# A change to a kernel

A Trainium2 kernel in raw Bass. Each change is traced through the code before it is run; then its result is given, and at the end why.

## The inputs

From the reference program:

~~~python
D_MODEL = 1024
BATCH = 1
SEQ = 256
DEPTH = 2
N_MIXERS = 2
N_HEADS = 16
HEAD_DIM = D_MODEL // N_HEADS
BLOCK_Q = 128
POOL_WINDOWS = (2, 4, 8, 16)
N_POOL_GROUPS = len(POOL_WINDOWS)
POOL_GROUP = D_MODEL // N_POOL_GROUPS
D_FF = 2816
PLE_DIM = 256
EPS = 1e-6
CHUNK = 64
Q_BLOCK = 128
ROPE_THETA = 10000.0
LN_EPS = 1e-5
RMS_EPS = 1e-6
DN_ALPHA = (2 * DEPTH) ** 0.25
DN_BETA = (8 * DEPTH) ** -0.25
N_MLA = (DEPTH + 1) // 2
N_DSA = DEPTH // 2
MLA_HEADS = 8
MLA_NOPE = 128
MLA_ROPE = 64
MLA_V = 128
MLA_Q_RANK = 384
MLA_KV_RANK = 256
MLA_IN = MLA_Q_RANK + MLA_KV_RANK + MLA_ROPE
DSA_HEADS = 8
DSA_HEAD_DIM = D_MODEL // DSA_HEADS
IDX_HEADS = 8
IDX_DIM = 64
DSA_TOPK_MAX = 256
DSA_HD = DSA_HEADS * DSA_HEAD_DIM
DSA_IN = 3 * DSA_HD + IDX_HEADS * IDX_DIM + IDX_DIM + IDX_HEADS
PEER_HEADS = 8
PEER_NKEYS = 128
PEER_EXPERTS = PEER_NKEYS * PEER_NKEYS
PEER_QDIM = 256
PEER_TOPK = 16
PEER_TOK_BLOCK = 128
_drawn_inputs = setup_inputs
def setup_inputs(seed=0):
    out = dict(first_inputs(seed))
    for name, value in second_inputs(seed + 1).items():
        if name != "x":
            out[name + "_2"] = value
    return out
def setup_inputs(seed=0):
    import zlib
    import numpy as np
    out = dict(_drawn_inputs(seed))
    spreads = {}
    factors = {'q_norm': 3.008,
     'k_norm': 3.19,
     'norm_ple': 3.528,
     'mla_q_norm_2': 8.0,
     'mla_kv_norm_2': 8.0}
    for name, (base, spread) in spreads.items():
        noise = np.random.default_rng([zlib.crc32(name.encode()), seed]).standard_normal(out[name].shape)
        drawn = base * np.exp(spread * noise) if base else spread * noise
        out[name] = __import__('jax').numpy.asarray(drawn.astype(out[name].dtype))
    for name, factor in factors.items():
        out[name] = (out[name] * factor).astype(out[name].dtype)
    return out
~~~

## The kernel

This version passes the check below. Parts that the changes do not touch are left out, as marked.

~~~python
import numpy as np
from contextlib import ExitStack, contextmanager
import concourse.bass as bass
from concourse import mybir
F32 = mybir.dt.float32
F32R = mybir.dt.float32r
U32 = mybir.dt.uint32
ALU = mybir.AluOpType
ACT = mybir.ActivationFunctionType
AX_X = mybir.AxisListType.X
P = 128
D = 1024
T = 256
TB = T // P
KD = D // P
DEPTH = 2
# ... lines 17 to 20 left out
EPS, LN_EPS = 1e-6, 1e-5
# ... lines 22 to 29 left out
RAW, SPLIT = 6, 4
# ... lines 31 to 33 left out
TURN = 12
RING = 6
# ... lines 36 to 42 stand in the diff
A_TMP, A_SOFT, A_LN = 22528, 24064, 25600
A_STICKC = 27136
A_FFN = 24576
A_XN, A_SQ = 28672, 30720
# ... lines 47 to 69 left out
POOL_HOT, ACT_HOT = 2, 2
# ... lines 71 to 74 left out
class Tally:
    def __init__(self, eng, start=()):
        self.eng, self.at, self.step, self.i = eng, dict(start), {}, None
    def value(self, sem):
        v = self.at.get(sem.name, 0)
        return v if self.i is None else v + self.step.get(sem.name, 0) * self.i
    def after(self, sem, n=1):
        self.at[sem.name] = self.at.get(sem.name, 0) + n
        return self.value(sem)
    skip = after
# ... lines 85 to 87 left out
        self.step = {s.name: n for s, n in steps}
# ... lines 89 to 95 left out
        self.i, self.step = None, {}
def program(nc, stream, x_in_dram, consts, stickc, poolc, scalec, ropec, lnc, subkeys, out):
    with ExitStack() as ctx:
# ... lines 99 to 107 left out
        act_hi = in_place("act_hi", [P, KD, T], hots_at)
        act_lo = in_place("act_lo", [P, KD, T], hots_at + 4 * KD * T)
# ... lines 110 to 118 left out
        cst = sb("cst", [P, N_CONST])
        zero = sb("zero", [1, P], F32R)
        small = sb("small", [P, 96])
# ... lines 122 to 126 left out
        ps = ctx.enter_context(nc.psum_tensor("ps", [P, 8, 512], F32))
        landed = [sem(f"landed{s}") for s in range(RAW)]
        hi_done = sem("hi_done")
        lo_done = sem("lo_done")
        unit_used = sem("unit_used")
        x_in, consts_in, stick_in, pool_in, rope_in, ln_in, subkeys_in = (
            sem(n) for n in ("x_in", "consts_in", "stick_in", "pool_in", "rope_in", "ln_in", "subkeys_in"))
        act_step = sem("act_step")
        dve_step = sem("dve_step")
        pool_step = sem("pool_step")
        pool_past = sem("pool_past")
        x_ready = sem("x_ready")
        stat_ready = sem("stat_ready")
        mean_ready = sem("mean_ready")
        var_ready = sem("var_ready")
        rstd_ready = sem("rstd_ready")
        rows_ready = sem("rows_ready")
        turned = sem("turned")
        turned_hi = sem("turned_hi")
        act_ready = sem("act_ready")
# ... lines 147 to 188 left out
        ident = cst[:, IDENT:IDENT + P]
        iota = cst[:, IOTA:IOTA + P]
        def area(at, n):
            return arena[:, at:at + n]
        def tok(at, n):
            return area(at, TB * n).rearrange("p (b n) -> p b n", b=TB)
        def blk(at, n, w=T):
# ... lines 196 to 202 stand in the diff
        keep = arena[:, :].rearrange("p (c t) -> p c t", t=T)
        stay, logw = blk(A_STAY, HEADS, PAIR), blk(A_LOGW, HEADS, PAIR)
        sigma = tok(A_Q, D)
        ln_g, ln_b = pad[:, 0:D], pad[:, D:2 * D]
        N_PAIRS = HEADS // 2
        near = pad[:, 0:HOT * ACT_HOT * NK].rearrange("p (s n) -> p s n", n=NK)
# ... lines 209 to 214 stand in the diff
                for s in range(RAW):
                    sp.wait_ge(unit_used, i * RAW + (s - RAW + 1))
                    sp.dma_start(raw[:, s, :], stream[i * RAW + s]).then_inc(landed[s], 16)
            sp.wait_ge(x_ready, TB * (4 * DEPTH + 2 * DEPTH))
            sp.dma_start(out.rearrange("(b p) d -> p b d", b=TB), x[:, :, :]).then_inc(out_done, 16)
            sp.wait_ge(out_done, 16)
# ... lines 221 to 233 stand in the diff
                m = area(A_STICKC, PAIR).unsqueeze(1).broadcast_to([P, 2, PAIR])
                soft = blk(A_SOFT, 4, PAIR)
                for p in range(N_PAIRS):
                    pool.wait_ge(soft_done, t.after(soft_done))
                    pool.tensor_tensor(stay[:, 2 * p:2 * p + 2, :], soft[:, 2 * (p % 2):2 * (p % 2) + 2, :], m,
                                       ALU.mult).then_inc(stay_ready, 1)
                for p in range(N_PAIRS):
                    pool.wait_ge(w_exp, t.after(w_exp))
# ... lines 242 to 264 stand in the diff
                pool.dma_start(area(at, ROPE_COLS), ropec).then_inc(rope_in, 16)
# ... lines 266 to 272 stand in the diff
                def one_hots(q, s):
                    first = small[:, 80 + 4 * s:80 + 4 * s + POOL_HOT]
                    pool.tensor_copy(first, hot[:, 0, bass.ds(q * 4, POOL_HOT)]).then_inc(pool_step, 1)
                    pool.wait_ge(pool_step, t.after(pool_step))
                    pool.sem_inc(pool_past, 1)
                    for j in range(POOL_HOT):
                        ins = pool.tensor_scalar(first_hot[:, s, j, :], iota, first[:, j:j + 1], None, ALU.is_equal)
# ... lines 280 to 284 left out
                        pool.wait_ge(gates_done, t.after(gates_done))
                        one_hots(n * HOT + (HOT + s), s)
# ... lines 287 to 308 stand in the diff
                    units[0] += 1
                    act.wait_ge(landed[u % RAW], t.after(landed[u % RAW], 16))
                    free = t.after(unit_used)
                    if u >= SPLIT:
                        act.wait_ge(unit_used, free)
                    act.activation(w_hi[:, u % SPLIT, :], raw[:, u % RAW, :], ACT.Copy).then_inc(hi_done, 1)
            def unit_steps(n):
                return [(landed[s], 16 * n // RAW) for s in range(RAW)] + [(unit_used, n)]
# ... lines 317 to 327 stand in the diff
                    if gain is None:
                        ins = act.activation(act_hi[:, 2 * b:2 * b + 2, :], ps[:, 4 + b, :], ACT.Copy)
                    else:
                        for k in (2 * b, 2 * b + 1):
# ... lines 332 to 337 stand in the diff
                    act.activation(dst[:, 512 * n:512 * n + 512], ps[:, b, :], ACT.Copy,
                                   scale=gain).then_inc(turned_kept, 1)
            def product_done():
                act.wait_ge(unit_used, t.value(unit_used))
            def keep_acc(dst, s, n=D, func=ACT.Copy):
                product_done()
# ... lines 344 to 351 stand in the diff
                    act.wait_ge(unit_used, t.value(unit_used) + units_after)
                    act.activation(silu[:, s, :], ps[:, 4 + s, 0:T], ACT.Silu).then_inc(silu_done, 1)
                    split()
                    act.wait_ge(h_ready, t.after(h_ready))
                    act.activation(h_hi[:, s, :], prod[:, s, :], ACT.Copy).then_inc(h_hi_ready, 1)
                    split(2)
                chunk(0, 2)
                with t.loop(5, [(h_ready, 4)] + unit_steps(12)):
                    for j in range(4):
                        chunk((j + 1) % 2)
                chunk(1)
            def stick_breaking():
                tmp, ln = blk(A_TMP, 4, PAIR), blk(A_LN, 4, PAIR)
                for p in range(N_PAIRS):
# ... lines 366 to 372 left out
                    act.activation(ln[:, 2 * (p % 2):2 * (p % 2) + 2, :], m, ACT.Ln,
                                   bias=cst[:, ONE:ONE + 1]).then_inc(ln_done, 1)
# ... lines 375 to 382 left out
            def heads_high(k, bank):
                act.wait_ge(o_done, t.after(o_done))
                act.activation(act_hi[:, k, :], ps[:, bank, 0:T], ACT.Copy).then_inc(o_hi, 1)
            def attention(sm_at, pt_at):
                sm, pT = blk(sm_at, H2, PAIR), blk(pt_at, H2, PAIR)
                for n in range(H2 + 2):
                    if n < H2:
                        act.wait_ge(max_ready, t.after(max_ready))
                        for b, (lo, hi) in enumerate(((0, P), (P, PAIR))):
                            ins = act.activation(sm[:, n, lo:hi], sm[:, n, lo:hi], ACT.Exp,
                                                 bias=stats[:, 2 * n + b:2 * n + b + 1],
                                                 accum_out=stats[:, 16 + 2 * n + b:17 + 2 * n + b])
                        ins.then_inc(e_done, 1)
                    if 1 <= n <= H2:
                        act.wait_ge(p_turned, t.after(p_turned))
                        act.activation(pT[:, n - 1, :], ps[:, 4 + (n - 1) % 2, 0:PAIR], ACT.Copy).then_inc(p_kept, 1)
                    if n >= 2:
                        heads_high(n - 2, 6 + n % 2)
            def layer_norm():
                for b in range(TB):
                    act.wait_ge(mean_ready, t.after(mean_ready))
# ... lines 404 to 413 stand in the diff
                    split(KD)
                    keep_acc(q_tok, 0)
# ... lines 416 to 419 left out
                    keep_turned(area(A_QT, 2048), range(4, 8), cst[:, QG:QG + 1])
                    keep_turned(area(A_KT, 2048), range(4), cst[:, KG:KG + 1])
                    stick_breaking()
                    split(KD)
                else:
# ... lines 425 to 440 stand in the diff
                    product_done()
                    for b in range(TB):
                        ins = act.activation(c_tok[:, b, :], acc(0, 704)[:, b, :], ACT.Copy)
                    ins.then_inc(acc_kept, 1)
                    act.wait_ge(acc_kept, KEPT_MLA)
                    for c, (lo, hi) in enumerate(((0, Q_RANK), (Q_RANK, Q_RANK + KV_RANK))):
                        for b in range(TB):
                            ins = act.activation(sq[:, b, lo:hi], c_tok[:, b, lo:hi], ACT.Square,
                                                 accum_out=small[:, 8 + 2 * c + b:9 + 2 * c + b])
                    ins.then_inc(stat_ready, 1)
                    for b in range(3):
                        act.wait_ge(turned, t.after(turned))
# ... lines 453 to 457 left out
                        ins.then_inc(turned_hi, 1)
# ... lines 459 to 477 left out
                else:
# ... lines 479 to 487 left out
                    act.wait_ge(turned, t.after(turned))
                    act.activation(area(S_KIT, T), ps[:, 2, 0:T], ACT.Copy).then_inc(turned_kept, 1)
                    keep_turned(area(A_QT, 2048), range(4, 8))
                    keep_turned(area(A_KT, 2048), range(4))
                    relu = blk(S_RELU, 2, PAIR)
# ... lines 493 to 496 left out
                        act.activation(relu[:, h % 2, :], ps[:, 4 + h % 4, 0:PAIR], ACT.Relu).then_inc(relu_done, 1)
                    t.skip(relu_used, 2)
# ... lines 499 to 506 stand in the diff
                    split()
                for r in range(8):
                    act.wait_ge(scores_done, t.after(scores_done))
                    act.activation(area(E_S + 512 * r, 512), ps[:, 4 + r % 4, :], ACT.Copy).then_inc(work_kept, 1)
                def activate(c, j):
                    act.wait_ge(unit_used, t.value(unit_used) + 1)
# ... lines 513 to 525 left out
                act.wait_ge(turned, t.after(turned))
                act.activation(hot[:, 0:2, :].rearrange("p a t -> p (a t)"), ps[:, 4, :], ACT.Copy).then_inc(hot_ready, 1)
                act.wait_ge(turned, t.after(turned))
                act.activation(hot[:, 2, :], ps[:, 5, 0:T], ACT.Copy).then_inc(hot_ready, 1)
                act.activation(hot[:, 3, :], ps[:, 5, 0:T], ACT.Copy, scale=-1.0).then_inc(hot_ready, 1)
                act.wait_ge(hot_ready, t.after(hot_ready, 3))
                def one_hots(q, s):
                    for j in range(ACT_HOT):
                        d = near[:, ACT_HOT * s + j, :]
                        ins = act.activation(d, iota, ACT.Abs, bias=hot[:, 1, bass.ds(q * 4 + (4 - ACT_HOT + j), 1)],
                                             scale=-1.0)
                    step(ins)
                    for j in range(ACT_HOT):
                        at = q * 4 + (4 - ACT_HOT + j)
                        ins = act.activation(second_hot[:, s, 4 - ACT_HOT + j, :], near[:, ACT_HOT * s + j, :], ACT.Relu,
                                             bias=hot[:, 2, bass.ds(at, 1)], scale=hot[:, 3, bass.ds(at, 1)])
# ... lines 542 to 550 left out
                def chunk_high(c, j):
                    act.activation(act_hi[:, j, :], keep[:, bass.ds(c, 1), :].rearrange("p a t -> p (a t)"),
                                   ACT.Copy).then_inc(eh_hi, 1)
# ... lines 554 to 565 left out
        def _(dve):
            t = Tally(dve)
            units = [0]
            def step(ins):
                ins.then_inc(dve_step, 1)
                dve.wait_ge(dve_step, t.after(dve_step))
            def split(n=1):
                for _ in range(n):
                    u = units[0]
                    units[0] += 1
# ... lines 576 to 588 stand in the diff
                    if gain is None:
                        ins = dve.tensor_tensor(act_lo[:, 2 * b:2 * b + 2, :].rearrange("p k t -> p (k t)"),
                                                ps[:, 4 + b, :],
                                                act_hi[:, 2 * b:2 * b + 2, :].rearrange("p k t -> p (k t)").bitcast(F32),
                                                ALU.subtract)
                    else:
                        for k in (2 * b, 2 * b + 1):
                            ins = low_with_gain(k, ps[:, 4 + b, (k % 2) * T:(k % 2) * T + T], gain)
                    ins.then_inc(act_ready, 1)
# ... lines 598 to 611 stand in the diff
                    split()
# ... lines 613 to 625 stand in the diff
            def head_norm(rows, scale, eps):
                dve.wait_ge(acc_kept, t.after(acc_kept))
                flat = rows.rearrange("p b n -> p (b n)")
                sqf = sq.rearrange("p b n -> p (b n)")
                step(dve.tensor_tensor(sqf, flat, flat, ALU.mult))
                step(dve.tensor_reduce(small[:, 32:64], sqf.rearrange("p (h d) -> p h d", d=HD), AX_X, ALU.add))
                dve.tensor_scalar(small[:, 32:64], small[:, 32:64], scale, eps, ALU.mult,
                                  ALU.add).then_inc(var_ready, 1)
                dve.wait_ge(rstd_ready, t.after(rstd_ready))
                heads = flat.rearrange("p (h d) -> p h d", d=HD)
                dve.tensor_tensor(heads, heads, small[:, 64:96].unsqueeze(2).broadcast_to([P, 32, HD]),
                                  ALU.mult).then_inc(rows_ready, 1)
            def heads_low(k, bank):
                dve.wait_ge(o_hi, t.after(o_hi))
                dve.tensor_tensor(act_lo[:, k, :], ps[:, bank, 0:T], act_hi[:, k, :].bitcast(F32),
                                  ALU.subtract).then_inc(act_ready, 1)
            def stick_breaking():
                ln, soft = blk(A_LN, 4, PAIR), blk(A_SOFT, 4, PAIR)
                for p in range(N_PAIRS):
# ... lines 645 to 649 left out
                    dve.scalar_tensor_tensor(soft[:, s, :], z, 0.0, ln[:, s, :], ALU.max,
                                             ALU.add).then_inc(soft_done, 1)
                    dve.scalar_tensor_tensor(logw[:, 2 * p:2 * p + 2, :], z, 0.0, ln[:, s, :], ALU.min,
                                             ALU.subtract).then_inc(z_used, 1)
                t.skip(stay_ready, 2)
                dve.wait_ge(z_used, N_PAIRS)
                for p in range(N_PAIRS + 2):
                    if p < N_PAIRS:
                        dve.wait_ge(c_done, t.after(c_done))
                        w = logw[:, 2 * p:2 * p + 2, :]
                        dve.tensor_tensor(w, w, ps[:, 2 * (p % 2):2 * (p % 2) + 2, 0:PAIR],
                                          ALU.subtract).then_inc(c_used, 1)
# ... lines 662 to 679 left out
            def attention(sm_at, mask, scale):
                sm = blk(sm_at, H2, PAIR)
                parts = ((0, P), (P, PAIR))
                for n in range(H2 + 3):
# ... lines 684 to 693 left out
                    if 1 <= n <= H2:
# ... lines 695 to 697 left out
                        for b, (lo, hi) in enumerate(parts):
                            ins = dve.tensor_scalar(sm[:, m, lo:hi], sm[:, m, lo:hi],
                                                    stats[:, 32 + 2 * m + b:33 + 2 * m + b], None, ALU.mult)
                        ins.then_inc(p_ready, 1)
# ... lines 702 to 720 stand in the diff
            split(SPLIT)
# ... lines 722 to 730 stand in the diff
                    split(KD)
                    head_norm(k_tok, 1.0 / HD, EPS)
# ... lines 733 to 764 stand in the diff
                    dve.wait_ge(acc_kept, t.after(acc_kept))
                    dve.wait_ge(rope_in, t.after(rope_in, 16))
                    tables = (M_ROPE, M_ROPE + 64)
                    krd = tok(M_KRD, P)
# ... lines 769 to 772 left out
                    dve.wait_ge(stat_ready, t.after(stat_ready))
                    dve.tensor_scalar(small[:, 0:2], small[:, 8:10], 1.0 / Q_RANK, EPS, ALU.mult, ALU.add)
                    dve.tensor_scalar(small[:, 2:4], small[:, 10:12], 1.0 / KV_RANK, EPS, ALU.mult,
                                      ALU.add).then_inc(var_ready, 1)
                    dve.wait_ge(rstd_ready, t.after(rstd_ready))
# ... lines 778 to 781 left out
                    ins.then_inc(rows_ready, 1)
                    for b in range(3):
                        dve.wait_ge(turned_hi, t.after(turned_hi))
                        for k in range(2 * b, min(2 * b + 2, 5)):
                            ins = low_with_gain(k, ps[:, 4 + b, (k % 2) * T:(k % 2) * T + T], G_MLA)
                        ins.then_inc(act_ready, 1)
                    split(2)
                    dve.wait_ge(acc_kept, t.after(acc_kept))
                    rope(heads_of(M_ROT, H2, ROPE), heads_of(M_QR, H2, ROPE), heads_of(M_RA, H2, ROPE),
                         heads_of(M_RB, H2, ROPE), tables, 32).then_inc(rows_ready, 1)
# ... lines 792 to 796 left out
                else:
# ... lines 798 to 809 left out
                    dve.tensor_copy(kid[:, :, IDX:P], kid[:, :, 0:IDX]).then_inc(rows_ready, 1)
                    split(KD)
                    dve.wait_ge(acc_kept, t.after(acc_kept))
                    rope(heads_of(S_QROT, H2, P), heads_of(A_Q, H2, P), heads_of(S_RA, H2, P),
                         heads_of(S_RB, H2, P), wide, 64).then_inc(rows_ready, 1)
                    split(KD)
                    dve.wait_ge(acc_kept, t.after(acc_kept))
                    rope(heads_of(S_KROT, H2, P), heads_of(A_K, H2, P), heads_of(S_RA, H2, P),
                         heads_of(S_RB, H2, P), wide, 64).then_inc(rows_ready, 1)
# ... lines 819 to 821 left out
                    for h in range(H2):
                        dve.wait_ge(relu_done, t.after(relu_done))
                        for b, (lo, hi) in enumerate(((0, P), (P, PAIR))):
# ... lines 825 to 828 left out
                            else:
                                ins = dve.scalar_tensor_tensor(score[:, lo:hi], r, w, score[:, lo:hi], ALU.mult,
                                                               ALU.add)
# ... lines 832 to 834 left out
                    step(dve.tensor_tensor(work, score, area(S_ROPE + 128, PAIR), ALU.add))
                    for _ in range(TOPK // 8):
                        dve.max(rank[:, 0:8], work[:, 0:P])
                        step(dve.max(rank[:, 8:16], work[:, P:PAIR]))
                        dve.match_replace(work[:, 0:P], rank[:, 0:8], work[:, 0:P], TAKEN)
# ... lines 840 to 848 stand in the diff
                eq = pad[:, X_EQ:X_EQ + T].rearrange("p (k a) -> p k a", k=K16)
                val, best, idx_f, ab_f = rank[:, 0:32], rank[:, 32:48], rank[:, 48:80], rank[:, 80:112]
# ... lines 851 to 854 left out
                i16 = cst[:, IOTA:IOTA + K16]
# ... lines 856 to 911 left out
                dve.tensor_tensor(g3, g3, small[:, 32:48].unsqueeze(2).broadcast_to([P, K16, K16]),
                                  ALU.subtract).then_inc(best_ready, 1)
# ... lines 914 to 916 left out
                dve.tensor_tensor(g3, g3, small[:, 64:80].unsqueeze(2).broadcast_to([P, K16, K16]),
                                  ALU.mult).then_inc(ranks_ready, 1)
# ... lines 919 to 931 left out
                def use_gates(q, s):
                    dve.wait_ge(gates_done, t.after(gates_done))
                    cols = keep[:, :, bass.ds(q * 4, 4)].rearrange("p c t -> p t c")
                    dve.tensor_tensor(cols, ps[:, 4 + s, :].rearrange("p (t c) -> p t c", t=4), cols,
                                      ALU.mult).then_inc(gates_used, 1)
# ... lines 937 to 945 left out
                def chunk_low(c, j):
                    dve.wait_ge(eh_hi, t.after(eh_hi))
                    dve.tensor_tensor(act_lo[:, j, :], keep[:, bass.ds(c, 1), :].rearrange("p a t -> p (a t)"),
                                      act_hi[:, j, :].bitcast(F32), ALU.subtract).then_inc(eh_ready, 1)
                for j in range(RING):
                    chunk_low(j, j)
                with t.loop(NK // TURN, [(hi_done, TURN), (eh_hi, TURN)]) as n:
                    for j in range(TURN):
                        split()
                        chunk_low(n * TURN + (RING + j), j % RING)
# ... lines 956 to 969 stand in the diff
                return units[0] - 1
            def mm3(dst, lhs, rhs, first, last, **kw):
                pe.matmul(dst, lhs[0], rhs[0], start=first, stop=False, **kw)
                pe.matmul(dst, lhs[0], rhs[1], start=False, stop=False, **kw)
                return pe.matmul(dst, lhs[1], rhs[0], start=False, stop=last, **kw)
            def w(s, lo, n):
                return w_hi[:, s % SPLIT, lo:lo + n], w_lo[:, s % RAW, lo:lo + n]
            def a(k, lo=0, n=T):
                return act_hi[:, k, lo:lo + n], act_lo[:, k, lo:lo + n]
            def rows(set_, n_units, n=D, fresh=True, at=0):
                for k in range(n_units):
                    if fresh and k % 2 == 0:
                        pe.wait_ge(act_ready, t.after(act_ready))
                    s = unit()
                    for b in range(TB):
                        lhs = a(at + k, P * b, P)
# ... lines 986 to 989 left out
                    ins.then_inc(unit_used, 1)
            def turn(blocks, bank):
                for n, src in enumerate(blocks):
                    for b in range(TB):
                        ins = pe.transpose(ps[:, bank, T * n + P * b:T * n + P * b + P], src[:, b, :], ident)
                ins.then_inc(turned, 1)
# ... lines 996 to 1004 stand in the diff
                              start=True, stop=False, skip_group_check=True)
            def ffn():
                def features(dst, fresh=False):
                    s = unit()
                    for k in range(KD):
                        if fresh and k % 2 == 0:
                            pe.wait_ge(act_ready, t.after(act_ready))
                        ins = mm3(dst, w(s, P * k, P), a(k), k == 0, k == KD - 1)
                    return ins
                def gate_up(s, fresh=False):
                    features(ps[:, 4 + s, 0:T], fresh).then_inc(unit_used, 1)
                    features(ps[:, 4 + s, T:2 * T]).then_inc(unit_used, 1)
                def down(s, last=False):
# ... lines 1018 to 1024 left out
                    ins.then_inc(unit_used, 1)
# ... lines 1026 to 1034 left out
            def stick_breaking():
# ... lines 1036 to 1048 left out
                for p in range(N_PAIRS + 1):
# ... lines 1050 to 1058 left out
                    if p >= 1:
                        q = p - 1
                        pe.wait_ge(w_ready, t.after(w_ready))
                        if q >= 4:
                            pe.wait_ge(act_ready, t.after(act_ready))
# ... lines 1064 to 1070 left out
                pe.wait_ge(act_ready, t.after(act_ready, 4))
            def attention(sm_at, pt_at, terms):
# ... lines 1073 to 1084 left out
                for n in range(1, H2 + 2):
# ... lines 1086 to 1094 left out
                    if n >= 2:
# ... lines 1096 to 1098 left out
                        if h >= 2:
                            pe.wait_ge(act_ready, t.after(act_ready))
# ... lines 1101 to 1107 left out
                pe.wait_ge(act_ready, t.after(act_ready, 2))
            pe.wait_ge(consts_in, 16)
            for i in range(DEPTH):
# ... lines 1111 to 1113 left out
                if i == 0:
# ... lines 1115 to 1119 left out
                    pe.wait_ge(rows_ready, t.after(rows_ready))
                    turn_rows(q_tok, range(4, 8))
                    pe.wait_ge(acc_kept, t.after(acc_kept))
                    pe.wait_ge(rows_ready, t.after(rows_ready))
# ... lines 1124 to 1126 left out
                else:
# ... lines 1128 to 1131 left out
                    for bank in range(4):
                        for n in range(2):
                            c = slice(P * (2 * bank + n), P * (2 * bank + n) + P)
                            dst = ps[:, 4 + bank, T * n:T * n + T]
# ... lines 1136 to 1138 left out
                        ins.then_inc(turned, 1)
                    pe.wait_ge(act_ready, t.after(act_ready, 4))
                    s0, s1 = unit(), unit()
                    for b in range(TB):
                        for g in range(4):
                            dst = ps[:, 2 * b + g // 2, T * (g % 2):T * (g % 2) + T]
                            mm3(dst, a(2 * g, P * b, P), w(s0, T * g, T), True, False)
                            ins = mm3(dst, a(2 * g + 1, P * b, P), w(s1, T * g, T), False, True)
                    ins.then_inc(unit_used, 2)
                norm()
                ffn()
                norm()
                rows(0, KD)
                sp_, s0, s1 = unit(), unit(), unit()
                for n, s in enumerate((s0, s1)):
# ... lines 1154 to 1156 left out
                            ins = mm3(ps[:, 4 + 2 * b + half, :], lhs, w(s, 512 * half, 512), n == 0, n == 1)
                ins.then_inc(unit_used, 3)
# ... lines 1159 to 1166 stand in the diff
                    pe.wait_ge(rows_ready, t.after(rows_ready))
                    c = [c_tok[:, :, P * k:P * k + P] for k in range(5)] + [krd]
                    for b in range(3):
                        turn(c[2 * b:2 * b + 2], 4 + b)
                    pe.wait_ge(act_ready, t.after(act_ready, 3))
# ... lines 1172 to 1175 left out
                    ins.then_inc(unit_used, 1)
# ... lines 1177 to 1179 left out
                    ins.then_inc(unit_used, 1)
                    def head_features(first_bank, depth, at):
                        for n in range(H2 * depth):
                            if n % 8 == 0:
                                if n:
                                    ins.then_inc(unit_used, 1)
# ... lines 1186 to 1189 left out
                        ins.then_inc(unit_used, 1)
# ... lines 1191 to 1196 left out
                    pe.wait_ge(rows_ready, t.after(rows_ready))
# ... lines 1198 to 1205 left out
                else:
# ... lines 1207 to 1213 left out
                    pe.wait_ge(rows_ready, t.after(rows_ready))
# ... lines 1215 to 1217 left out
                    pe.wait_ge(rows_ready, t.after(rows_ready))
                    turn_rows(tok(S_QROT, D), range(4, 8))
                    pe.wait_ge(turned_kept, t.after(turned_kept, 3))
                    pe.wait_ge(rows_ready, t.after(rows_ready))
                    turn_rows(tok(S_KROT, D), range(4))
                    pe.wait_ge(turned_kept, t.after(turned_kept, 8))
                    qiT, kiT = blk(S_IT, 4), area(S_KIT, T)
# ... lines 1225 to 1230 left out
                                            start=True, stop=True)
                        ins.then_inc(i_done, 1)
# ... lines 1233 to 1250 stand in the diff
                for r in range(8):
                    if r >= 4:
# ... lines 1253 to 1287 left out
                def expert_down(j, last=False):
# ... lines 1289 to 1294 left out
                    ins.then_inc(unit_used, 1)
# ... lines 1296 to 1300 left out
def _columns(w, chunk=P):
# ... lines 1302 to 1360 left out
def _consts(v):
    c = np.zeros((P, N_CONST), np.float32)
# ... lines 1363 to 1368 left out
    c[:, G_MLA:G_MLA + 3] = v["mla_q_norm_2"][0].reshape(3, P).T
    c[:, G_MLA + 3:G_MLA + 5] = v["mla_kv_norm_2"][0].reshape(2, P).T
    for i in range(DEPTH):
# ... lines 1372 to 1377 stand in the diff
    stick = np.zeros((P, STICK_COLS), np.float32)
    stick[:, 0:T] = k < q
# ... lines 1380 to 1383 left out
    for g, w in enumerate(WINDOWS):
# ... lines 1385 to 1390 left out
    for at, dim in ((0, ROPE), (512, P)):
# ... lines 1392 to 1397 left out
    chunk = np.arange(T) // 64
# ... lines 1399 to 1427 left out
~~~

## The check

Each version is built for the chip and then run in the instruction-level simulator with its race detector on. The run must end, and the outputs must be finite and agree with the reference within bounds. A version can fail by a data race, a semaphore race, a deadlock, NaN or inf, wrong values, a read of memory that it has not written, or a refusal by the build. The simulator fills memory that was never written with NaN and refuses most reads of bytes that still belong to an earlier tile.

## Change 1, to the kernel above

~~~diff
--- before.py
+++ after.py
@@ -36,7 +36,8 @@
 HOT = 4
 IDENT, IOTA, HALF, ONE, QG, KG, G_MLA = 0, 128, 256, 257, 258, 259, 260
 G_NORM = 265
-N_CONST = G_NORM + 8 * KD
+G_LN = G_NORM + 8 * KD
+N_CONST = G_LN + 2 * DEPTH * 2 * KD
 ARENA = NK * T
 A_Q, A_K, A_V, A_QT, A_KT = 0, 2048, 4096, 6144, 8192
 A_STAY, A_LOGW = 10240, 16384
@@ -196,7 +197,8 @@
             return area(at, n * w).rearrange("p (k t) -> p k t", k=n)
         def acc(s, n=D):
             return ps[:, 4 * s:4 * s + 4, :].rearrange("p (b h) c -> p b (h c)", b=TB)[:, :, 0:n]
-        xn, sq = tok(A_XN, D), tok(A_SQ, 1024)
+        diag, sq = tok(A_XN, P), tok(A_SQ, D)
+        xT = blk(A_XN, KD)
         q_tok, k_tok, v_tok = tok(A_Q, D), tok(A_K, D), tok(A_V, D)
         qT, kT = blk(A_QT, KD), blk(A_KT, KD)
         silu, prod = blk(A_FFN, 2), blk(A_FFN + 2 * T, 2)
@@ -209,6 +211,7 @@
         block = ctx.enter_context(nc.Block())
         @block.sync
         def _(sp):
+            sp.dma_start(x[:, :, :], x_in_dram.rearrange("(b p) d -> p b d", b=TB)).then_inc(x_in, 16)
             for u in range(RAW):
                 sp.dma_start(raw[:, u, :], stream[u]).then_inc(landed[u], 16)
             with sp.Fori(1, N_UNITS // RAW) as i:
@@ -221,13 +224,15 @@
         @block.gpsimd
         def _(pool):
             t = Tally(pool)
-            pool.dma_start(x[:, :, :], x_in_dram.rearrange("(b p) d -> p b d", b=TB)).then_inc(x_in, 16)
             pool.dma_start(cst[:, :], consts).then_inc(consts_in, 16)
             pool.wait_ge(consts_in, 16)
             def power(src, dst, n):
                 pool.wait_ge(var_ready, t.after(var_ready))
                 pool.tensor_tensor(small[:, dst:dst + n], small[:, src:src + n],
                                    cst[:, HALF:HALF + 1].broadcast_to([P, n]), ALU.pow).then_inc(rstd_ready, 1)
+            def norm():
+                for b in range(TB):
+                    power(b, 16 + b, 1)
             def x_changed():
                 pool.wait_ge(x_ready, t.after(x_ready, TB))
             def stick_breaking():
@@ -242,23 +247,23 @@
                     w = logw[:, 2 * p:2 * p + 2, :]
                     pool.tensor_tensor(w, w, m, ALU.mult).then_inc(w_ready, 1)
             for i in range(DEPTH):
-                power(0, 16, TB)
+                norm()
                 x_changed()
                 if i == 0:
                     pool.dma_start(area(A_STICKC, STICK_COLS), stickc).then_inc(stick_in, 16)
                 else:
                     pool.dma_start(area(A_POOLC, 2048), poolc).then_inc(pool_in, 16)
                     pool.dma_start(area(A_SCALE, D), scalec).then_inc(pool_in, 16)
-                power(0, 16, TB)
+                norm()
                 if i == 0:
                     power(32, 64, 32)
                     power(32, 64, 32)
                     pool.wait_ge(stick_in, t.after(stick_in, 16))
                     stick_breaking()
                 x_changed()
-                power(0, 16, TB)
+                norm()
                 x_changed()
-                power(0, 16, TB)
+                norm()
                 x_changed()
             for i in range(DEPTH):
                 at = M_ROPE if i == 0 else S_ROPE
@@ -266,7 +271,7 @@
                 pool.dma_start(pad[:, :], lnc[2 * i]).then_inc(ln_in, 16)
                 if i == 0:
                     power(0, 16, 4)
-                power(0, 16, TB)
+                norm()
                 x_changed()
                 pool.dma_start(area(E_SK, 2048), subkeys[i]).then_inc(subkeys_in, 16)
                 pool.wait_ge(hot_ready, t.after(hot_ready, 3))
@@ -287,22 +292,15 @@
                 t.skip(gates_done, HOT)
                 pool.wait_ge(gates_used, t.after(gates_used, T // 4))
                 pool.dma_start(pad[:, :], lnc[2 * i + 1]).then_inc(ln_in, 16)
-                power(0, 16, TB)
+                norm()
                 x_changed()
         @block.scalar
         def _(act):
             t = Tally(act, {unit_used.name: -SPLIT})
             units = [0]
-            xs = [0]
             def step(ins):
                 ins.then_inc(act_step, 1)
                 act.wait_ge(act_step, t.after(act_step))
-            def x_changed():
-                if xs[0]:
-                    act.wait_ge(x_ready, t.after(x_ready, TB))
-                else:
-                    act.wait_ge(x_in, 16)
-                xs[0] += 1
             def split(n=1):
                 for _ in range(n):
                     u = units[0]
@@ -317,11 +315,16 @@
             def looped_split(turns, n):
                 with t.loop(turns, unit_steps(n)):
                     split(n)
-            def squares():
-                x_changed()
+            def squares(pending=0, first=False):
                 for b in range(TB):
+                    if first:
+                        act.wait_ge(x_in, 16)
+                    else:
+                        act.wait_ge(x_ready, t.after(x_ready))
                     act.activation(sq[:, b, :], x[:, b, :], ACT.Square,
                                    accum_out=small[:, 8 + b:9 + b]).then_inc(stat_ready, 1)
+                    if b < pending:
+                        split()
             def turned_high(gain=None, banks=4):
                 for b in range(banks):
                     act.wait_ge(turned, t.after(turned))
@@ -332,6 +335,16 @@
                             ins = act.activation(act_hi[:, k, :], ps[:, 4 + b, (k % 2) * T:(k % 2) * T + T],
                                                  ACT.Copy, scale=cst[:, gain + k:gain + k + 1])
                     ins.then_inc(turned_hi, 1)
+            def turned_ln(n):
+                for b in range(4):
+                    act.wait_ge(turned, t.after(turned))
+                    for k in (2 * b, 2 * b + 1):
+                        g = G_LN + 2 * KD * n + k
+                        ins = act.activation(xT[:, k, :], ps[:, 4 + b, (k % 2) * T:(k % 2) * T + T], ACT.Identity,
+                                             scale=cst[:, g:g + 1], bias=cst[:, g + KD:g + KD + 1])
+                    step(ins)
+                    act.activation(act_hi[:, 2 * b:2 * b + 2, :], xT[:, 2 * b:2 * b + 2, :],
+                                   ACT.Copy).then_inc(turned_hi, 1)
             def keep_turned(dst, banks, gain=1.0):
                 for n, b in enumerate(banks):
                     act.wait_ge(turned, t.after(turned))
@@ -344,8 +357,8 @@
                 for b in range(TB):
                     ins = act.activation(dst[:, b, :], acc(s, n)[:, b, :], func)
                 ins.then_inc(acc_kept, 1)
-            def norm(g):
-                squares()
+            def norm(g, pending=0, first=False):
+                squares(pending, first)
                 turned_high(G_NORM + KD * g)
             def ffn():
                 def chunk(s, units_after=1):
@@ -404,10 +417,14 @@
                     act.activation(sq[:, b, :], x[:, b, :], ACT.Square,
                                    bias=small[:, 12 + b:13 + b],
                                    accum_out=small[:, 10 + b:11 + b]).then_inc(stat_ready, 1)
-            split(SPLIT)
-            act.wait_ge(consts_in, 16)
             for i in range(DEPTH):
-                norm(4 * i)
+                if i == 0:
+                    squares(0, True)
+                    split(SPLIT)
+                    act.wait_ge(consts_in, 16)
+                    turned_high(G_NORM)
+                else:
+                    norm(4 * i, 2)
                 ffn()
                 norm(4 * i + 1)
                 if i == 0:
@@ -425,16 +442,19 @@
                     split(KD)
                     keep_acc(q_tok, 0)
                     turned_high()
-                    split(2)
-                norm(4 * i + 2)
+                    split()
+                norm(4 * i + 2, i)
                 ffn()
                 norm(4 * i + 3)
                 split(KD)
                 keep_acc(sigma, 0, D, ACT.Sigmoid)
-                split(3)
+                split(1 if i == 0 else 3)
+            t.skip(x_ready, TB)
             for i in range(DEPTH):
-                x_changed()
-                turned_high()
+                if i == 0:
+                    turned_high()
+                else:
+                    turned_ln(1)
                 if i == 0:
                     c_tok = tok(M_C, 704)
                     split(KD)
@@ -499,8 +519,7 @@
                     attention(S_SM, S_PT)
                 split(KD)
                 layer_norm()
-                x_changed()
-                turned_high()
+                turned_ln(2 * i)
                 for n in range(2 * H2):
                     act.wait_ge(unit_used, t.value(unit_used) + 1)
                     act.activation(area(E_Q + T * n, T), ps[:, 4 + n % 4, 0:T], ACT.Copy).then_inc(work_kept, 1)
@@ -576,13 +595,12 @@
                     dve.wait_ge(hi_done, t.after(hi_done))
                     dve.tensor_tensor(w_lo[:, u % RAW, :], raw[:, u % RAW, :],
                                       w_hi[:, u % SPLIT, :].bitcast(F32), ALU.subtract).then_inc(lo_done, 1)
-            def product_done():
-                dve.wait_ge(unit_used, t.at[hi_done.name] - SPLIT)
-            def variance(n=TB, at=8):
-                dve.wait_ge(stat_ready, t.after(stat_ready, n))
-                dve.tensor_scalar(small[:, 0:TB], small[:, at:at + TB], 1.0 / D,
-                                  EPS if at == 8 else LN_EPS, ALU.mult, ALU.add).then_inc(var_ready, 1)
-                dve.wait_ge(rstd_ready, t.after(rstd_ready))
+            def product_done(pending=0):
+                dve.wait_ge(unit_used, t.at[hi_done.name] + pending - SPLIT)
+            def variance(b, at, eps):
+                dve.wait_ge(stat_ready, t.after(stat_ready))
+                dve.tensor_scalar(small[:, b:b + 1], small[:, at + b:at + b + 1], 1.0 / D, eps, ALU.mult,
+                                  ALU.add).then_inc(var_ready, 1)
             def turned_low(gain=None):
                 for b in range(4):
                     dve.wait_ge(turned_hi, t.after(turned_hi))
@@ -598,14 +616,23 @@
             def low_with_gain(k, src, gain):
                 return dve.scalar_tensor_tensor(act_lo[:, k, :], src, cst[:, gain + k:gain + k + 1],
                                                 act_hi[:, k, :].bitcast(F32), ALU.mult, ALU.subtract)
-            def norm(g):
-                variance()
+            def turned_ln():
+                for b in range(4):
+                    dve.wait_ge(turned_hi, t.after(turned_hi))
+                    dve.tensor_tensor(act_lo[:, 2 * b:2 * b + 2, :], xT[:, 2 * b:2 * b + 2, :],
+                                      act_hi[:, 2 * b:2 * b + 2, :].bitcast(F32), ALU.subtract).then_inc(act_ready, 1)
+            def norm(g, pending=0):
                 for b in range(TB):
-                    dve.tensor_scalar(xn[:, b, :], x[:, b, :], small[:, 16 + b:17 + b], None,
+                    variance(b, 8, EPS)
+                    if b < pending:
+                        split()
+                    dve.wait_ge(rstd_ready, t.after(rstd_ready))
+                    dve.tensor_scalar(diag[:, b, :], ident, small[:, 16 + b:17 + b], None,
                                       ALU.mult).then_inc(rows_ready, 1)
+                split(max(0, pending - TB))
                 turned_low(G_NORM + KD * g)
             def ffn():
-                def chunk(s):
+                def chunk(s, units_after=2):
                     dve.wait_ge(silu_done, t.after(silu_done))
                     dve.tensor_tensor(prod[:, s, :], silu[:, s, :], ps[:, 4 + s, T:2 * T],
                                       ALU.mult).then_inc(h_ready, 1)
@@ -613,13 +640,13 @@
                     dve.wait_ge(h_hi_ready, t.after(h_hi_ready))
                     dve.tensor_tensor(h_lo[:, s, :], prod[:, s, :], h_hi[:, s, :].bitcast(F32),
                                       ALU.subtract).then_inc(h_lo_ready, 1)
-                    split(2)
+                    split(units_after)
                 chunk(0)
                 with t.loop(5, [(silu_done, 4), (h_hi_ready, 4), (hi_done, 12)]):
                     for j in range(4):
                         chunk((j + 1) % 2)
-                chunk(1)
-                product_done()
+                chunk(1, 1)
+                product_done(1)
                 for b in range(TB):
                     dve.scalar_tensor_tensor(x[:, b, :], acc(0)[:, b, :], 0.5, x[:, b, :], ALU.mult,
                                              ALU.add).then_inc(x_ready, 1)
@@ -702,19 +729,24 @@
                     if n >= 3:
                         heads_low(n - 3, 6 + (n - 3) % 2)
             def layer_norm():
-                product_done()
+                product_done(1)
                 for b in range(TB):
                     step(dve.scalar_tensor_tensor(x[:, b, :], x[:, b, :], ALPHA, acc(0)[:, b, :], ALU.mult,
                                                   ALU.add, accum_out=small[:, 8 + b:9 + b]))
                     dve.tensor_scalar(small[:, 12 + b:13 + b], small[:, 8 + b:9 + b], -1.0 / D, None,
                                       ALU.mult).then_inc(mean_ready, 1)
-                variance(TB, 10)
                 dve.wait_ge(mean_ready, t.after(mean_ready, TB))
+                for b in range(TB):
+                    variance(b, 10, LN_EPS)
+                    if b == 0:
+                        split()
+                    dve.wait_ge(rstd_ready, t.after(rstd_ready))
+                    dve.tensor_scalar(x[:, b, :], x[:, b, :], small[:, 12 + b:13 + b], small[:, 16 + b:17 + b],
+                                      ALU.add, ALU.mult).then_inc(rows_ready, 1)
+            def finish_x():
                 dve.wait_ge(ln_in, t.after(ln_in, 16))
                 for b in range(TB):
                     xb = x[:, b, :]
-                    step(dve.tensor_scalar(xb, xb, small[:, 12 + b:13 + b], small[:, 16 + b:17 + b], ALU.add,
-                                           ALU.mult))
                     step(dve.tensor_tensor(xb, xb, ln_g, ALU.mult))
                     dve.tensor_tensor(xb, xb, ln_b, ALU.add).then_inc(x_ready, 1)
             step(dve.memset(zero[:, :].bitcast(F32), 0.0))
@@ -722,9 +754,9 @@
             dve.wait_ge(x_in, 16)
             dve.wait_ge(consts_in, 16)
             for i in range(DEPTH):
-                norm(4 * i)
+                norm(4 * i, 3 * i)
                 ffn()
-                norm(4 * i + 1)
+                norm(4 * i + 1, 1)
                 if i == 0:
                     split(KD)
                     head_norm(q_tok, 1.0, HD * EPS)
@@ -733,32 +765,35 @@
                     split(KD)
                     t.skip(acc_kept)
                     stick_breaking()
-                    split(KD)
-                    product_done()
+                    split(KD - 1)
+                    product_done(1)
                     for b in range(TB):
                         dve.tensor_tensor(x[:, b, :], acc(0)[:, b, :], x[:, b, :], ALU.add).then_inc(x_ready, 1)
                 else:
                     split(KD)
                     t.skip(acc_kept)
                     turned_low()
-                    split(2)
                     dve.wait_ge(pool_in, t.after(pool_in, 32))
-                    product_done()
+                    product_done(2)
                     for b in range(TB):
                         step(dve.tensor_tensor(sq[:, b, :], acc(0)[:, b, :], area(A_SCALE, D), ALU.mult))
                         dve.tensor_tensor(x[:, b, :], sq[:, b, :], x[:, b, :], ALU.add).then_inc(x_ready, 1)
-                norm(4 * i + 2)
+                norm(4 * i + 2, i + 1)
                 ffn()
-                norm(4 * i + 3)
+                norm(4 * i + 3, 1)
                 split(KD)
-                split(3)
                 dve.wait_ge(acc_kept, t.after(acc_kept))
-                product_done()
+                product_done(3)
                 for b in range(TB):
                     step(dve.tensor_tensor(sq[:, b, :], acc(1)[:, b, :], sigma[:, b, :], ALU.mult))
                     dve.tensor_tensor(x[:, b, :], sq[:, b, :], x[:, b, :], ALU.add).then_inc(x_ready, 1)
+            split(3)
             for i in range(DEPTH):
-                turned_low()
+                if i == 0:
+                    turned_low()
+                else:
+                    turned_ln()
+                    finish_x()
                 if i == 0:
                     c_tok = tok(M_C, 704)
                     split(KD)
@@ -840,9 +875,10 @@
                         step(dve.match_replace(work[:, P:PAIR], rank[:, 8:16], work[:, P:PAIR], TAKEN))
                     step(dve.tensor_scalar(sel, work, TAKEN / 2, NEG, ALU.is_gt, ALU.mult))
                     attention(S_SM, sel, P ** -0.5)
-                split(KD)
+                split(KD - 1)
                 layer_norm()
-                turned_low()
+                turned_ln()
+                finish_x()
                 split(2 * H2)
                 p0, p1 = pad[:, X_P0:X_P0 + T], pad[:, X_P1:X_P1 + T]
                 ca, cb = pad[:, X_CA:X_CA + T], pad[:, X_CB:X_CB + T]
@@ -956,14 +992,13 @@
                 for j in range(NK % TURN - RING):
                     split()
                     chunk_low(NK - NK % TURN + RING + j, j % RING)
-                split(RING)
+                split(RING - 1)
                 layer_norm()
+            finish_x()
         @block.tensor
         def _(pe):
             t = Tally(pe)
             units = [0]
-            def x_changed():
-                pe.wait_ge(x_ready, t.after(x_ready, TB))
             def unit():
                 pe.wait_ge(lo_done, t.after(lo_done))
                 units[0] += 1
@@ -996,9 +1031,20 @@
             def turn_rows(src, banks):
                 for n, bank in enumerate(banks):
                     turn([src[:, :, P * k:P * k + P] for k in (2 * n, 2 * n + 1)], bank)
+            def turn_x(ready, product=False):
+                for b in range(TB):
+                    pe.wait_ge(ready, t.after(ready))
+                    for k in range(KD):
+                        dst = ps[:, 4 + k // 2, T * (k % 2) + P * b:T * (k % 2) + P * b + P]
+                        src = x[:, b, P * k:P * k + P]
+                        if product:
+                            ins = pe.matmul(dst, src, diag[:, b, :], start=True, stop=True)
+                        else:
+                            ins = pe.transpose(dst, src, ident)
+                        if b == TB - 1 and k % 2:
+                            ins.then_inc(turned, 1)
             def norm():
-                pe.wait_ge(rows_ready, t.after(rows_ready, TB))
-                turn_rows(xn, range(4, 8))
+                turn_x(rows_ready, True)
             def open_acc():
                 for b in range(4):
                     pe.matmul(ps[:, b, :], zero[0:1, :], zero[0:1, :].unsqueeze(1).broadcast_to([1, 4, P]),
@@ -1159,8 +1205,7 @@
                 t.skip(acc_kept)
             t.skip(x_ready, TB * (4 * DEPTH - 1))
             for i in range(DEPTH):
-                x_changed()
-                turn_rows(x, range(4, 8))
+                turn_x(x_ready if i == 0 else rows_ready)
                 if i == 0:
                     c_tok, krd = tok(M_C, 704), tok(M_KRD, P)
                     rows(0, KD, 704)
@@ -1233,18 +1278,18 @@
                     t.skip(relu_done, 4)
                     attention(S_SM, S_PT, lambda h: ((kT[:, h, :], qT[:, h, :]),))
                 rows(0, KD, fresh=False)
-                x_changed()
-                turn_rows(x, range(4, 8))
-                pe.wait_ge(act_ready, t.after(act_ready, 4))
-                def expert_features(bank):
+                turn_x(rows_ready)
+                def expert_features(bank, fresh=False):
                     s = unit()
                     for k in range(KD):
+                        if fresh and k % 2 == 0:
+                            pe.wait_ge(act_ready, t.after(act_ready))
                         ins = mm3(ps[:, 4 + bank, 0:T], w(s, P * k, P), a(k), k == 0, k == KD - 1)
                     ins.then_inc(unit_used, 1)
                 for n in range(2 * H2):
                     if n >= 4:
                         pe.wait_ge(work_kept, t.after(work_kept))
-                    expert_features(n % 4)
+                    expert_features(n % 4, n == 0)
                 pe.wait_ge(work_kept, t.after(work_kept, 4))
                 pe.wait_ge(subkeys_in, t.after(subkeys_in, 16))
                 queries, keys = blk(E_Q, 16), blk(E_SK, 16, NK)
@@ -1372,6 +1417,10 @@
         for n, name in enumerate(("norm_ffn1", "norm_mix", "norm_ffn2", "norm_ple")):
             at = G_NORM + KD * (4 * i + n)
             c[:, at:at + KD] = v[name][i].reshape(KD, P).T
+    for n, name in enumerate(("ln_gain_2", "ln_bias_2")):
+        for m in range(2 * DEPTH):
+            at = G_LN + KD * (2 * m + n)
+            c[:, at:at + KD] = v[name].reshape(2 * DEPTH, KD, P)[m].T
     return c
 def _shape_tables():
     k, q = np.arange(P)[:, None], np.arange(T)[None, :]
~~~

### Trace

1. Hunks in order, no judgement.
 - Constants: `G_LN` and 64 more `cst` columns; `_consts` fills them.
 - `xn` becomes `diag = tok(A_XN, P)` (256 columns), plus `xT = blk(A_XN, KD)` (28672 to 30720); `sq` keeps 30720 to 32768.
 - The x load moves from the gpsimd to the sync queue.
 - Pool: `norm()` is two one-column powers on small[b] to small[16+b].
 - Scalar: `squares` waits x_ready per b; `pending` splits; new `turned_ln`; `t.skip(x_ready, TB)`.
 - Vector: `product_done(pending)`, per-b `variance`, `diag` in `norm`, `turned_ln`, `finish_x`, moved splits.
 - Tensor: `x_changed` goes; `turn_x` transposes per b into banks 4 to 7, either plainly or by a product with `diag`; `expert_features` waits act_ready per pair.

2. Space and fill. `G_LN` = 265 + 64 = 329 and `N_CONST` = 329 + 2*2*2*8 = 393. Use: `g = G_LN + 16*n + k`, bias at g+8. Fill: `G_LN + KD*(2*m + n)`, the same layout. Layer indices used are n = 0, 1, 2; DVE's `finish_x` applies the pad gain and bias to x itself. Growth is 256 bytes per partition. The arena ends at 128*256 = 32768, where `sq` ends.

3. Arithmetic of the product form. `pe.matmul(dst, src, diag[:, b, :])` gives src.T @ diag, that is feature row f, token column t, scaled by rstd[t]: the transpose of the old xn. Every product has start=True and nothing accumulates, so clearing a bank's bits leaves the earlier columns' data intact. The fp32 destination is 128 columns, inside one bank. Sound.

4. Per-b statistics. DVE `variance(0, 8, EPS)` waits one stat_ready, writes small[0] and increments var_ready; pool `power(0, 16, 1)` answers with rstd_ready 1; DVE writes diag[0] and increments rows_ready; then b = 1. Scalar increments stat_ready once per b. In `layer_norm`, at = 10 reads small[10+b], which scalar's accum_out wrote. Pool calls `norm()` at each former `power(0, 16, TB)`, and `power(0, 16, 4)` still serves MLA. The counts agree.

5. Could the unit counts deadlock? After `ffn`, DVE has one fewer split, so hi_done + 1 - 4 is the same target as before, and `norm(4*i + 1, 1)` makes it up. Mixer i = 0: `split(KD - 1)`, `product_done(1)`, then pending i+1 = 1. Mixer i = 1: two splits go, `product_done(2)`, pending 2. Scalar there does `split()` plus pending i = 1, two in all. PLE: `product_done(3)`; for i = 0 DVE pays in `norm(4, 3)` as 1 + 1 + 1 and scalar as 1 + 2; for i = 1 both do three. Scalar's split after squares b = 0 needs only unit_used, which product completion has already reached. `layer_norm` holds back one and pays it at b = 0. No cycle appears.

6. x_ready on scalar: the first norm uses x_in, the other seven norms take 14, and `t.skip(x_ready, TB)` makes 16. The sync engine's final wait is TB*12 = 24 = 16 + four `finish_x` of 2. Balanced.

7. `finish_x` overwrites x in place: does a transpose still read it? DVE `turned_ln` waits four turned_hi, each following a `turned` that PE raises only at b = 1, k odd. All x reads are over by then. For pad, pool's next `lnc` load follows `x_changed`, which waits for `finish_x`. Closed.

8. `turn_x` writes all four banks 4 to 7 for b = 0 before it waits for b = 1. Which reader of those banks may still be running? Inside a norm the semaphore is rows_ready, raised by the diag write. For `norm(4)` after PLE i = 0, both reads `acc(1)[:, b, :]` sit in a `step(...)`, which waits for completion before any diag is written. That closes it. After `layer_norm` the accumulator is acc(0), banks 0 to 3, so `turn_x(rows_ready)` does not meet it.

9. The remaining use is `turn_x(x_ready if i == 0 else rows_ready)` at i = 0 of the second loop. PE's tally: `t.skip(x_ready, TB * (4 * DEPTH - 1))` = 14, then `t.after(x_ready)` gives a wait for 15 at b = 0 and 16 at b = 1. The old code waited for 16 before any transpose.
 Count 15 is the last PLE's b = 0 add: `dve.tensor_tensor(x[:, b, :], sq[:, b, :], x[:, b, :], ALU.add).then_inc(x_ready, 1)`. After it DVE still executes b = 1: `step(dve.tensor_tensor(sq[:, b, :], acc(1)[:, b, :], sigma[:, b, :], ALU.mult))`.
 `acc(1)` is `ps[:, 4:8, :]` split "(b h)" with b = 2, so b = 1 is banks 6 and 7. PE with b = 0 runs k = 0..7 into `ps[:, 4 + k // 2, T * (k % 2) + P * b : ...]`; k = 4..7 hit banks 6 and 7, columns 0 to 127 and 256 to 383. Those are bytes that DVE reads.

10. Does another wait order them? On PE, between the PLE's `ins.then_inc(unit_used, 3)` and `turn_x` there are only skips, which do not wait. `turn_x`'s next wait is for b = 1, after all eight writes. On DVE, between the b = 0 read and the b = 1 read, there is only the wait for an earlier DVE step. Scalar's `turned_high` comes after `turned`, too late. `split(3)` follows the reads. Nothing orders the pair.
 The Trainium skill, in its PSUM page, says that a TensorE write and a VectorE read of one bank and quadrant at once raise `PSUM_COLLISION`, even on disjoint columns, and colliding reads return wrong data. Here the bytes overlap as well. The DVE read spans 1024 fp32 columns from PSUM, while PE needs only four 128-column transposes before reaching bank 6, so overlap is likely too.

11. Remaining places. `expert_features(…, n == 0)` consumes four act_ready at even k, equal to the removed wait of 4. `xT` against `diag`: they share 28672, but `diag` is used only in the first loop. The `act_hi` reads in DVE `turned_ln` follow turned_hi. What else lives around `xT` in the second loop lies partly in unprinted offsets.

12. Weighing: values, counts and space hold where visible. The one fault is the missing order between PE's early b = 0 transposes into banks 6 and 7 and DVE's read of `acc(1)[:, 1, :]` at the end of the second layer. It exists on every schedule as an unordered pair, so the race detector is expected to report it before any output is compared.

Verdict before the run: it fails with a data race (chance of passing: 4 in 100).

### Result

The version failed with a data race.

~~~text
PsumBankConflict: PSUM bank conflict (core 0): PE WRITE(ps) and the earlier DVE READ(ps) both use PSUM bank 6, partitions 0-31, and nothing orders them: the earlier instruction is DVE instruction #667 and engine PE is only synchronized with DVE instructions through #666.
Prior Instruction I-4696 : DVE TensorTensor out=[dt.float32@arena_set+31744:[[32768, 128], [1, 1024]]] in=[dt.float32@ps_set+3072:[[4096, 128], [1, 1024]], dt.float32@arena_set+1024:[[32768, 128], [1, 1024]]] op=AluOpType.mult  update:S[dve_step]++1
Current Instruction I-9975 :  PE Matmult out=[dt.float32@ps_set+3072:[[4096, 128], [1, 128]]] in=[dt.float32@cst_set:[[393, 128], [1, 128]], dt.float32@x_set+512:[[2048, 128], [1, 128]]] start_tensor_calc=True stop_tensor_calc=True is_transpose=True tile_size=(128, 128) tile_position=(0, 0) 
~~~

## Trying a fix

Steps 9 and 10 found this fault: DVE instruction #667 is the b = 1 read of `acc(1)` from bank 6, and #666 is the b = 0 add behind `x_ready` 15. PE needs a wait for 16 before its first transpose.

~~~diff
--- before.py
+++ after.py
@@ -1206,4 +1206,6 @@
             t.skip(x_ready, TB * (4 * DEPTH - 1))
             for i in range(DEPTH):
+                if i == 0:
+                    pe.wait_ge(x_ready, t.value(x_ready) + TB)
                 turn_x(x_ready if i == 0 else rows_ready)
                 if i == 0:
~~~

`t.value(x_ready)` is 14 here, so PE waits for 16, which follows both DVE reads of banks 4 to 7. The waits for 15 and 16 inside `turn_x` then hold already, and the tally stays unchanged. DVE reaches 16 without needing these transposes, so no cycle arises. The other `turn_x` calls wait for `rows_ready`, raised after the PSUM reads. The remaining risk is a fault further on, around `xT` and left-out offsets. Chance of passing: 84 in 100.

The patched version passed the check.

The pass confirms that the wait for 16 closes the pair; it was not run on a chip. The patch cures the fault. "before its first transpose" is stricter than needed: the b = 0 transposes with k = 0 to 3 write banks 4 and 5, whose read is complete at 15. So this one call gives up its early b = 0 transposes, while the per-b waits for `rows_ready` remain. By the code, a wait before k = 4 would serve too (not run).

## Why change 1 failed

The deciding rule is in the Trainium skill's PSUM page: a TensorE write and a VectorE read of one bank and quadrant at once raise `PSUM_COLLISION` and spoil the read. Before the change, PE's `x_changed` waited for both halves of x before any transpose. On a chip, harm follows if the two overlap in time, and PE also overwrites columns that DVE needs (not run).

The trace in hindsight. The trace's forecast was right, and by the true cause. Steps 9 and 10 decided it, and both hold.

Step 5 is false in a word. It says scalar's split "needs only unit_used"; `split` first waits for `landed[u % RAW]` too. The forecast does not rest on it.

Step 10's "overlap is likely" is a guess about timing, which no run measured. Step 11 left the surroundings of `xT` open on unprinted offsets; the patched version passes with the same `xT`, so in the simulator no fault shows there.

To carry over. When one wait for a whole tensor is split into a wait per half, check that each half's semaphore also covers every PSUM bank its early writes touch, including banks from which the producer still reads the other half.
